# A change to a kernel

A Trainium2 kernel in raw Bass. Each change is traced through the code before it is run; then its result is given, and at the end why.

## The inputs

From the reference program:

~~~python
D_MODEL = 1024
BATCH = 1
SEQ = 512
DEPTH = 1
DEC_BATCH = 1
DEC_SEQ = 32
PAST_LEN = 128
CHUNK = 64
QBLOCK = 128
H_D = 4
DK_D = 64
DV_D = 128
H_R = 4
DK_R = 128
DV_R = 128
MIX_WIDTH = H_D * DV_D + H_R * DV_R
IN_COLS = 2 * H_D * 2 * DK_D + H_D * DV_D + 2 * H_R * DK_R + 2 * H_R * DV_R
N_MEM = 256
H_X = 4
HD_X = D_MODEL // H_X
PEER_HEADS = 8
N_KEYS = 128
N_EXPERTS = N_KEYS * N_KEYS
PEER_TOPK = 16
D_KEY = 256
PEER_BLOCK = 256
EPS = 1e-6
kernel_name = 'hybrid_diffattn_retnet_peer_stream_step'
_drawn_inputs = setup_inputs
def setup_inputs(seed: int = 0) -> dict:
    key = jax.random.key(seed)
    ks = jax.random.split(key, 32)
    nrm = lambda k, shape, s: jax.random.normal(k, shape, jnp.float32) * s
    gain = lambda k, shape: 1.0 + 0.01 * jax.random.normal(k, shape, jnp.float32)
    return {
        'x_prompt': nrm(ks[0], (BATCH, SEQ, D_MODEL), 1.0),
        'x_sample': nrm(ks[1], (DEC_BATCH, DEC_SEQ, D_MODEL), 1.0),
        'mem_prompt': nrm(ks[2], (BATCH, N_MEM, D_MODEL), 1.0),
        'cache_da_k': nrm(ks[3], (DEPTH, DEC_BATCH, PAST_LEN, H_D, 2, DK_D), 1.0),
        'cache_da_v': nrm(ks[4], (DEPTH, DEC_BATCH, PAST_LEN, H_D, DV_D), 1.0),
        'state_ret': nrm(ks[5], (DEPTH, DEC_BATCH, H_R, DK_R, DV_R), 1.0),
        'cache_mem_k': nrm(ks[6], (DEPTH, DEC_BATCH, N_MEM, H_X, HD_X), 1.0),
        'cache_mem_v': nrm(ks[7], (DEPTH, DEC_BATCH, N_MEM, H_X, HD_X), 1.0),
        'g_mix': gain(ks[8], (DEPTH, D_MODEL)),
        'w_in': nrm(ks[9], (DEPTH, D_MODEL, IN_COLS), D_MODEL ** -0.5),
        'lam_q1': nrm(ks[10], (DEPTH, DK_D), 0.1),
        'lam_k1': nrm(ks[11], (DEPTH, DK_D), 0.1),
        'lam_q2': nrm(ks[12], (DEPTH, DK_D), 0.1),
        'lam_k2': nrm(ks[13], (DEPTH, DK_D), 0.1),
        'g_da': gain(ks[14], (DEPTH, H_D, DV_D)),
        'g_ret': gain(ks[15], (DEPTH, H_R, DV_R)),
        'w_out': nrm(ks[16], (DEPTH, MIX_WIDTH, D_MODEL), MIX_WIDTH ** -0.5),
        'g_cross': gain(ks[17], (DEPTH, D_MODEL)),
        'g_mem': gain(ks[18], (DEPTH, D_MODEL)),
        'w_xq': nrm(ks[19], (DEPTH, D_MODEL, D_MODEL), D_MODEL ** -0.5),
        'w_xk': nrm(ks[20], (DEPTH, D_MODEL, D_MODEL), D_MODEL ** -0.5),
        'w_xv': nrm(ks[21], (DEPTH, D_MODEL, D_MODEL), D_MODEL ** -0.5),
        'w_xo': nrm(ks[22], (DEPTH, D_MODEL, D_MODEL), D_MODEL ** -0.5),
        'g_ffn': gain(ks[23], (DEPTH, D_MODEL)),
        'w_pq': nrm(ks[24], (DEPTH, D_MODEL, PEER_HEADS * D_KEY), D_MODEL ** -0.5),
        'peer_k1': nrm(ks[25], (DEPTH, PEER_HEADS, N_KEYS, D_KEY // 2), (D_KEY // 2) ** -0.5),
        'peer_k2': nrm(ks[26], (DEPTH, PEER_HEADS, N_KEYS, D_KEY // 2), (D_KEY // 2) ** -0.5),
        'peer_u': nrm(ks[27], (DEPTH, N_EXPERTS, D_MODEL), D_MODEL ** -0.5),
        'peer_v': nrm(ks[28], (DEPTH, N_EXPERTS, D_MODEL), PEER_HEADS ** -0.5),
        'g_final': gain(ks[29], (D_MODEL,)),
    }
def setup_inputs(seed=0):
    import zlib
    import numpy as np
    out = dict(_drawn_inputs(seed))
    spreads = {}
    factors = {'g_mix': 2.877,
     'lam_q1': 5.719,
     'g_da': 19.953,
     'g_ret': 5.601,
     'g_cross': 8.0,
     'g_mem': 5.785,
     'g_ffn': 29.264,
     'g_final': 34.167,
     'cache_da_k': 7.273,
     'cache_da_v': 8.0}
    for name, (base, spread) in spreads.items():
        noise = np.random.default_rng([zlib.crc32(name.encode()), seed]).standard_normal(out[name].shape)
        drawn = base * np.exp(spread * noise) if base else spread * noise
        out[name] = __import__('jax').numpy.asarray(drawn.astype(out[name].dtype))
    for name, factor in factors.items():
        out[name] = (out[name] * factor).astype(out[name].dtype)
    return out
~~~

## The kernel

This version passes the check below. Parts that the changes do not touch are left out, as marked.

~~~python
from contextlib import ExitStack
import numpy as np
import concourse.bass as bass
from concourse import mybir
ALU = mybir.AluOpType
ACT = mybir.ActivationFunctionType
AX_X = mybir.AxisListType.X
F32 = mybir.dt.float32
F32R = mybir.dt.float32r
BF16 = mybir.dt.bfloat16
U32 = mybir.dt.uint32
P = 128
D = 1024
# ... lines 14 to 24 left out
PH = 8
KEYS = 128
TOPK = 16
# ... lines 28 to 43 left out
HALF_SLOT = {QD: 0, KD: 1, VD: 0, KR: 1, QR: 0, VR: 0, GR: 1}
N_WO = 7 * HEADS
N_XQ = N_WO + C
N_XO = N_XQ + 2 * HEADS
FRONT = N_XO + C
S_QR, S_MK0, S_KR, S_MK1, S_VR, S_GR, S_MV0 = range(7)
S_MV1, S_QD, S_KD, S_VD = range(4)
RAW_SLOT = {QD: S_QD, KD: S_KD, VD: S_VD, QR: S_QR, KR: S_KR, VR: S_VR, GR: S_GR}
XO_SLOT = [4, 5, 2, 3, 0, 1, 2, 3]
# ... lines 53 to 65 stand in the diff
EXP_AFTER = (0, 1, 6, 12, 18)
EARLY = 2
LOW_EVERY = 4.6
ZEROS = 64
ZROW = ND * KEYS * KEYS // (ZEROS * P)
ZW = ZROW // 4
# ... lines 72 to 86 stand in the diff
    def place(self, name, shape, dt=F32):
        at = -(-self.end // 32) * 32
        self.start_of[name] = at
        self.end = at + (2 if dt == BF16 else 4) * int(np.prod(shape[1:]))
        return self.nc.alloc_sbuf_tensor_at(name, shape, dt, offset=at)
class Steps:
    def __init__(self, eng, sem):
        self.eng, self.sem, self.here = eng, sem, 0
    def restart(self):
        self.eng.sem_clear(self.sem)
        self.here = 0
    def link(self, ins):
        ins.then_inc(self.sem, 1)
        self.here += 1
        self.eng.wait_ge(self.sem, self.here)
def encoder_step(nc, d):
    with ExitStack() as whole:
        def sem(name):
            return whole.enter_context(nc.semaphore(name))
# ... lines 106 to 110 left out
        ident = plan.place("ident", [P, P])
# ... lines 112 to 121 left out
        bank = [whole.enter_context(nc.psum_tensor(f"bank{b}", [P, 512], F32)) for b in range(8)]
# ... lines 123 to 159 left out
        chunk_free = sem("chunk_free")
        pk_landed = [sem("pk_landed0"), sem("pk_landed1")]
        sc_ready, sc_taken = sem("sc_ready"), sem("sc_taken")
        dif_ready, gexp_ready, head_ready = sem("dif_ready"), sem("gexp_ready"), sem("head_ready")
        zero_ready, zero_landed = sem("zero_ready"), sem("zero_landed")
        scattered = [sem(f"scattered{t}") for t in range(NTD)]
        act_stored = [sem(f"act_stored{j}") for j in range(GROUP)]
        gate_ready, odd_ready = sem("gate_ready"), sem("odd_ready")
        mixed_high, mixed_low, last_low = sem("mixed_high"), sem("mixed_low"), sem("last_low")
# ... lines 169 to 174 stand in the diff
        samp_ready, shuf_landed = sem("samp_ready"), sem("shuf_landed")
        sact_landed = [sem(f"sact_landed{b}") for b in range(NB)]
        row_landed = [sem(f"row_landed{p}") for p in range(VROWS)]
        row_used = sem("row_used")
        ys_ready, xs_added, sqs_ready, sums_s_ready, rms_s_ready = (
            sem("ys_ready"), sem("xs_added"), sem("sqs_ready"), sem("sums_s_ready"), sem("rms_s_ready"))
        halves = Plan(nc, plan.end)
        hs = [halves.place(n, [P, C, T], F32R) for n in ("h_hi", "h_lo")]
        us01 = [halves.place(n, [P, 2, C, P], F32R) for n in ("u_hi", "u_lo")]
# ... lines 184 to 217 left out
        over_S = Plan(nc, front.start_of["S"])
        h2.append(over_S.place("h2_lo", [P, C, T], F32R))
        assert over_S.end <= front.start_of["st"]
        assert front.end <= ZEROS_AT
        zeros = Plan(nc, ZEROS_AT).place("zeros", [P, ZW])
        first = Plan(nc, halves.end)
        us23 = [first.place(n, [P, 2, C, P], F32R) for n in ("u_hi_2", "u_lo_2")]
        us = [[us01[k][:, q] for q in range(2)] + [us23[k][:, q] for q in range(2)] for k in range(2)]
        late_at = first.end
# ... lines 227 to 232 stand in the diff
        over_w = Plan(nc, plan.start_of["wring"] + 4 * 4 * C * P)
        hx_w = over_w.place("hx_w", [P, 5, T])
        assert over_w.end <= plan.end
        hx = [hx_w[:, c] for c in range(5)] + [sq[:, 0], sq[:, 1], sq_sum[:]]
        ret = Plan(nc, late_at)
        sc = ret.place("sc", [P, PH, 2, NT, KEYS])
        scores_now = ret.place("scores_now", [P, 2, NT, KEYS])
        pk = ret.place("pk", [P, 2, 2, KEYS])
        qpT = ret.place("qpT", [P, 2, T])
        hit = ret.place("hit", [P, NT * TOPK, TOPK])
        same = ret.place("same", [P, TOPK * (PH - 1) * TOPK])
        more = ret.place("more", [P, NTD, TOPK])
        scr = ret.place("scr", [P, TOPK * TOPK])
        cand = ret.place("cand", [P, TOPK, TOPK])
        v16 = ret.place("v16", [P, 2, NT, TOPK])
        i16 = ret.place("i16", [P, 2, NT, TOPK], U32)
        c16 = ret.place("c16", [P, NT, TOPK])
        p16 = ret.place("p16", [P, NT, TOPK], U32)
        keyf = ret.place("keyf", [P, 2, NT, TOPK])
        rank = ret.place("rank", [P, 2, NT * TOPK], U32)
        rankf = ret.place("rankf", [P, 2, NT * TOPK])
        picks = ret.place("picks", [P, 2, NT * TOPK])
        number = ret.place("number", [P, 1])
        tokf = ret.place("tokf", [P, NT])
        at = ret.place("at", [P, NT, TOPK])
        gsum = ret.place("gsum", [P, 2, NT])
        ret.end = max(ret.end, late_at + 56 * 1024)
        gexp = ret.place("gexp", [P, PH, NT, TOPK])
        gate = ret.place("gate", [P, PH, NT, TOPK])
        gidx = ret.place("gidx", [P, PH, NT, TOPK], U32)
        cell = ret.place("cell", [P, PH, NT, TOPK])
        total = ret.place("total", [P, PH, NTD, TOPK])
        assert ret.end <= ZEROS_AT
        picked = Plan(nc, ret.start_of["pk"])
        es = picked.place("es", [P, PH, TOPK])
        eu = picked.place("eu", [P, 2, P], U32)
        au = picked.place("au", [P, 2, P], U32)
        eidx = picked.place("eidx", [P, NB, STEPS], U32)
        aidx = picked.place("aidx", [P, NB, STEPS], U32)
        gk_of = picked.place("gk_of", [P, 2, P])
        gk = picked.place("gk", [P, NB, STEPS])
        sact = picked.place("sact", [P, NB, STEPS])
# ... lines 275 to 278 left out
        after_hs = Plan(nc, halves.start_of["u_hi"] - 4 * NB * D)
        acc = after_hs.place("acc", [P, NB, D])
        rows_late = Plan(nc, plan.end)
        vrow += [rows_late.place(f"vrow{q}", [P, D]) for q in range(ROWS_EARLY, VROWS)]
        assert rows_late.end <= after_hs.start_of["acc"]
# ... lines 284 to 286 left out
        w_lo = late.place("w_lo", [P, RING, ND], F32R)
        aring = [late.place(n, [P, GROUP, ND]) for n in ("a0", "a1")]
        gring = [late.place(n, [P, GROUP, ND]) for n in ("g0", "g1")]
        wf = late.place("wf", [P, 2, ND])
# ... lines 291 to 294 left out
        gate_groups = table_of_gates.rearrange("(g j p t) -> g p j t", j=GROUP, p=P, t=ND)
# ... lines 296 to 298 left out
        xg = over_h.place("xg", [P, C, NG])
        assert over_h.end <= after_hs.start_of["acc"] + 4 * (NB - 1) * D
        block = whole.enter_context(nc.Block())
        def half(h):
            return slice(h * HT, (h + 1) * HT)
        def tile_cols(t):
            return slice(TILES[t][0], TILES[t][0] + TILES[t][1])
        CONSTS = [(ident, "ident"), (ones, "ones"), (eps, "eps"), (gains, "gains"), (par, "par"),
# ... lines 307 to 313 left out
        CROSS_EARLY, CROSS_LAST = list(range(2 * (HEADS - 1))), [2 * HEADS - 2, 2 * HEADS - 1]
# ... lines 315 to 327 left out
        def _(sp):
# ... lines 329 to 337 left out
            def weights(slot, src):
                sp.dma_start(wring[:, slot], src).then_inc(w_landed[slot], 16)
# ... lines 340 to 491 left out
            def load_keys(slot, src):
                sp.dma_start(pk[:, slot], src).then_inc(pk_landed[slot], 16)
# ... lines 494 to 499 left out
            with sp.Fori(0, PH // 2 - 1) as i:
# ... lines 501 to 530 left out
            last = KEYS // GROUP - 1
            def load_acts(g, p):
                sp.dma_start(aring[p][:], d["act"][g].rearrange("j p t -> p j t")[:, :, 0:ND]).then_inc(ag_landed[p], 16)
# ... lines 534 to 536 left out
                load_acts(g, p)
                sp.dma_start(gring[p][:], gate_groups[g]).then_inc(ag_landed[p], 16)
            def weighed_tile(g, j, table, nxt):
                made_low(g, j, False)
                sp.sem_inc(passed, 1)
                weights(j, table[nxt, j])
                sp.wait_ge(w_made, (g - W0) * GROUP + j + 1)
                sp.dma_start(d["act"][g, j], actb[:, j]).then_inc(act_stored[j], 16)
            for j in range(GROUP):
# ... lines 546 to 552 stand in the diff
                    weighed_tile(g, j, d["u"] if g < last else d["v"], g + 1 if g < last else last)
                    if j == 1:
                        if g < last:
                            load_gates(g + 1)
                        if W0 < g <= W0 + 2:
                            for k in range(GROUP):
                                sp.wait_ge(act_stored[k], 16 + 16 * g)
                            load_acts(g - 1, (g - 1 - W0) % 2)
            def second_tiles(q, nxt):
                for j in range(GROUP):
                    sp.wait_ge(low_ready, q * GROUP + (KEYS + j + 1 - POOL_TILES))
                    sp.sem_inc(passed, 1)
                    weights(j, d["v"][nxt, j])
            def group_at(q):
                return last if q == 0 else W0 + q - 1 if q < WEIGHED else q - WEIGHED
            for q in range(WEIGHED):
                second_tiles(q, group_at(q + 1))
                if q == 0:
                    for j in range(GROUP):
                        sp.wait_ge(act_stored[j], 16 + 16 * (KEYS // GROUP))
                if q:
                    sp.wait_ge(w_ready, q * GROUP + GROUP)
                    if q + 2 < WEIGHED:
# ... lines 576 to 582 left out
            with sp.Fori(0, W0 // 2 - 1) as i:
                for r in range(2):
                    second_tiles(i * 2 + (WEIGHED + r), i * 2 + (r + 1))
# ... lines 586 to 593 left out
        def _(pool):
# ... lines 595 to 599 left out
            def low_odd(before):
                for c in range(1, C, 2):
                    pool.wait_ge(hhi_ready, C * before + c + 1)
                    pool.tensor_tensor(hs[1][:, c], mixedT[:, c], hs[0][:, c].bitcast(F32),
                                       ALU.subtract).then_inc(odd_ready, 1)
            def low_mixed(first, chunks, to):
                for k, c in enumerate(chunks):
                    pool.wait_ge(mixed_high, first + k + 1)
                    pool.tensor_tensor(to[1][:, c], mixedT[:, c], to[0][:, c].bitcast(F32),
# ... lines 609 to 628 left out
            low_block(N_XQ + 1, XQ + 1, 1)
            with pool.Fori(0, HEADS) as i:
                for b in range(2):
                    low_block(i * 2 + (N_XQ + 2 + b), XQ + b, b)
            low_mixed(C, CROSS_EARLY, h2)
            for b in range(2, C):
                low_block(N_XO + b, XO_SLOT[b], b % 2)
            for j in range(4):
                low_block(FRONT + j, j, j % 2)
# ... lines 638 to 644 stand in the diff
                    pool.wait_ge(zero_landed, 16 * ZEROS)
# ... lines 646 to 656 stand in the diff
                ).then_inc(scattered[t], 16)
            cells = 0
            for b in range(NPQ - 4, NPQ):
                low_block(FRONT + b, b % 4, b % 2)
                if b >= NPQ - 2:
                    for n in range(cells, cells + EARLY):
                        scatter(n)
                    cells += EARLY
            for j in range(POOL_TILES):
                low_block(FRONT + NPQ + j, j, j)
                for n in range(cells, cells + EARLY):
                    scatter(n)
                cells += EARLY
# ... lines 670 to 676 stand in the diff
                    out=vrow[n % VROWS][:], out_offset=None,
                    in_=d["v"].rearrange("g j k c n -> (g j k) (c n)"),
                    in_offset=bass.IndirectOffsetOnAxis(ap=eidx[:, b, j:j + 1], axis=0),
                ).then_inc(row_landed[n % VROWS], 16)
            def gather_activation(b, j):
                pool.indirect_dma_start(
                    out=sact[:, b, j:j + 1], out_offset=None,
                    in_=d["act"].rearrange("g j p (t one) -> (g j p t) one", one=1),
# ... lines 685 to 710 stand in the diff
            assert not cells
        @block.tensor
        def _(pe):
            def norm_sums(k, n):
                pe.wait_ge(sq_used, C * (k + 1) + 2)
                if k:
                    pe.wait_ge(rms_ready, k)
                if n == T:
                    pe.matmul(bank[6][:, 0:HT], ones[:], sq_sum[:, 0:HT], start=True, stop=True)
# ... lines 720 to 731 left out
            def chunk_normed(k, before, c):
                if c % 2:
                    pe.wait_ge(odd_ready, C // 2 * before + (c + 1) // 2)
# ... lines 735 to 739 left out
            def product(out, slot, c, h, first, last, of=hs):
                return passes(out, us[0][slot][:, c], us[1][slot][:, c], of[0][:, c, half(h)],
                              of[1][:, c, half(h)], first, last)
            def as_normed(outs, slot, k, before, done):
                for c in range(C):
                    chunk_normed(k, before, c)
# ... lines 746 to 749 left out
            def as_split(outs, slot, before, done, of, free=False):
                for c in range(C):
                    pe.wait_ge(xl_ready, before + c + 1)
                    for h in range(2):
                        m = product(outs[h][:, 0:HT], slot, c, h, c == 0, c == C - 1, of)
# ... lines 755 to 765 left out
            def turn_values(taken, free):
                pe.wait_ge(in_taken, taken)
                pe.wait_ge(in_taken, free)
                for t in range(NT):
                    rows = TILES[t][1]
                    out = bank[0][:, t * P:(t + 1) * P] if t < 4 else bank[1][0:rows, 0:P]
                    m = pe.transpose(out, vT[:, tile_cols(t)], ident[:])
# ... lines 773 to 787 left out
            def scores(i, t):
# ... lines 789 to 793 left out
                for m_ in range(2):
                    ps = slice(DK * m_, DK * m_ + DK)
# ... lines 796 to 804 left out
            def turn(i, t):
# ... lines 806 to 810 left out
                if t < 4:
                    for k in range(t + 1):
                        m = pe.transpose(bank[4][:, k * P:(k + 1) * P], S[:, t % 2, 0, k * P:(k + 1) * P], ident[:])
                else:
                    pe.transpose(bank[4][:, 0:rows], S[0:rows, 0, 0, 0:PAST], ident[0:rows, 0:rows])
                    m = pe.transpose(bank[4][0:TS, P:P + rows], S[0:rows, 0, 0, PAST:PAST + TS],
                                     ident[0:rows, 0:rows])
# ... lines 818 to 830 left out
            def sums(src, ready_sem, value, done):
                pe.wait_ge(ready_sem, value)
                pe.matmul(bank[6][:, 0:HT], ones[:], src[:, 0:HT], start=True, stop=True)
                pe.matmul(bank[7][:, 0:HT], ones[:], src[:, HT:T], start=True, stop=True).then_inc(done, 1)
            def mixer_turn(i, last):
# ... lines 836 to 861 left out
                for t in range(NT):
                    rows = TILES[t][1]
                    out = bank[0][:, t * P:(t + 1) * P] if t < 4 else bank[1][0:rows, 0:P]
                    m = pe.transpose(out, krT[:, tile_cols(t)], ident[:])
# ... lines 866 to 887 left out
                for t in range(NT):
# ... lines 889 to 891 left out
                    if t:
                        before = st[:, t - 1] if t < 4 else st_in[:]
                        m = pe.matmul(out, before, qs[:, q0:q0 + rows], start=False, stop=True)
# ... lines 895 to 915 left out
            def output_unit(n, taken, done, b, slot, h, chunks, last_ready, of):
                halves_ready(b + n)
                pe.wait_ge(taken, b * 2 + (h + 1))
                for c in chunks:
                    if c in last_ready:
                        pe.wait_ge(last_low, last_ready[c])
                    m = product(bank[h][:, 0:HT], slot, c, h, c == 0, c == C - 1, of)
                if C - 1 in chunks:
                    m.then_inc(done, 1)
            def output_projection(n, taken, done, begun, last_ready, of):
                for b in range(2):
                    for h in range(2):
                        chunks = [c for c in range(C) if b or c not in begun]
                        output_unit(n, taken, done, b, b, h, chunks, last_ready, of)
                with pe.Fori(0, C // 2 - 1) as i:
                    for slot in range(2):
                        for h in range(2):
                            output_unit(n, taken, done, i * 2 + (2 + slot), slot, h, range(C), {}, of)
            MIXED_READY = {c: k + 1 for k, c in enumerate(MIXED_LAST)}
            CROSS_READY = {c: k + 3 for k, c in enumerate(CROSS_LAST)}
# ... lines 936 to 955 left out
            def cross_head(i, last):
                def xscores(t):
# ... lines 958 to 964 left out
                    src = mkT if t < 4 else cmk
                    for c in range(2):
                        m = pe.matmul(bank[2 + t % 2][0:rows, 0:MEM], xqT[:, c, tile_cols(t)], src[:, c],
                                      start=c == 0, stop=c == 1)
                    m.then_inc(xs_ready, 1)
                def xturn(t):
# ... lines 971 to 975 left out
                    for k in range(2):
                        m = pe.transpose(bank[4][:, k * P:k * P + rows], E[0:rows, t % 2, k * P:(k + 1) * P],
                                         ident[0:rows, 0:rows])
                    m.then_inc(xt_ready, 1)
                def xvalues(t):
# ... lines 981 to 988 left out
                    src = mv if t < 4 else cmv
                    for b in range(2):
                        o = bank[5 + t % 2][:, b * P:b * P + rows]
                        for k in range(2):
                            m = pe.matmul(o, src[:, k, b * P:(b + 1) * P], eT[:, k * P:k * P + rows],
# ... lines 994 to 1058 left out
            with pe.Fori(0, PH // 2 - 2) as i:
                two_heads(i + 1, False, False)
            two_heads(PH // 2 - 1, False, True)
# ... lines 1062 to 1073 left out
            pe.wait_ge(sc_taken, 1 + PH)
            for j in range(GROUP):
                first_products(0, j, True)
            with pe.Fori(0, KEYS // GROUP - U1_GROUPS) as i:
                for j in range(GROUP):
                    first_products(i + U1_GROUPS, j, False)
            def weighed(b, s, last):
                return passes(bank[b][:, 0:ND], us[0][s][:, b], us[1][s][:, b], w_hi[:, s, 0:ND], w_lo[:, s],
                              False, last)
            def opened(b):
                pe.matmul(bank[b][:, 0:TP], us[0][0][:, b], w_hi[:, 0], start=True, stop=False)
                pe.matmul(bank[b][:, 0:ND], us[0][0][:, b], w_lo[:, 0], start=False, stop=False)
                return pe.matmul(bank[b][:, 0:ND], us[1][0][:, b], w_hi[:, 0, 0:ND], start=False, stop=False)
            def second_ready(x):
                pe.wait_ge(low_ready, x + (KEYS + 1 - POOL_TILES))
# ... lines 1089 to 1094 left out
            second_ready(0)
            for b in (4, 5, 6, 7, 0, 1, 2, 3):
                if b == 0:
                    pe.wait_ge(unit_taken, 4 + 2 * (NPQ + KEYS))
                m = opened(b)
            m.then_inc(unit_done, 2)
            for j in range(1, GROUP):
                second_products(0, j)
            with pe.Fori(0, KEYS // GROUP - 2) as i:
# ... lines 1104 to 1114 stand in the diff
            second_ready(KEYS - 1)
            for b in range(C):
                weighed(b, 2, False)
                weighed(b, 3, True).then_inc(y_ready, 1)
            pe.wait_ge(y_taken, 1)
            pe.wait_ge(row_used, NROWS)
            for c in range(C):
                m = pe.matmul(bank[0][:, c * NG:(c + 1) * NG], acc[:, NB - 1, c * P:(c + 1) * P], fold[:],
                              start=True, stop=True)
# ... lines 1124 to 1130 left out
            for c in range(C):
                m = pe.matmul(bank[1][:, 0:NG], ones[:], sq_s[:, c], start=c == 0, stop=c == C - 1)
# ... lines 1133 to 1138 left out
        def _(act):
            def squares(chunk, src, n, parity):
                act.wait_ge(sq_used, chunk + 1)
                act.activation(sq[:, parity, 0:n], src, ACT.Square).then_inc(sq_ready, 1)
# ... lines 1143 to 1166 left out
            def high_mixed(c, to=hs):
                act.activation(to[0][:, c], mixedT[:, c], ACT.Copy).then_inc(mixed_high, 1)
            def output_highs(k, taken, done, blocks, to):
                for m in range(C):
# ... lines 1171 to 1174 left out
                    act.activation(to[0][:, m], xT[:, m], ACT.Copy, scale=gains[:, k, m:m + 1]).then_inc(xh_ready, 1)
# ... lines 1176 to 1193 left out
            def unit(n, dst, src, fn=ACT.Copy, scale=1.0):
                act.wait_ge(in_done, n)
                act.activation(dst, src, fn, scale=scale).then_inc(in_taken, 1)
# ... lines 1197 to 1381 left out
            def gate_exp(unit):
                act.wait_ge(dif_ready, unit + 1)
                mine = gexp[:, slice(*EXP_HEADS[unit])].rearrange("p h t k -> p (h t k)")
                act.activation(mine, mine, ACT.Exp).then_inc(gexp_ready, 1)
            def two_heads(i, first, last):
                for j in range(2):
                    for s in range(2):
# ... lines 1389 to 1399 left out
                        if first and b == 0:
                            roots(NORM_FFN, T)
                            for rows, t in ((slice(0, P), slice(0, NT - 1)), (slice(0, TS), slice(NT - 1, NT))):
# ... lines 1403 to 1418 left out
            with act.Fori(0, PH // 2 - 2) as i:
                two_heads(i + 1, False, False)
            gate_exp(0)
            two_heads(PH // 2 - 1, False, True)
# ... lines 1423 to 1447 left out
            groups(g, KEYS // GROUP - 1 - g)
            def w_high(x, s, p):
                act.wait_ge(wf_ready, x + (1 - WEIGHED * GROUP))
                act.activation(w_hi[:, s, 0:ND], wf[:, p], ACT.Copy).then_inc(whi_ready, 1)
            def w_high_made(x):
                q, j = x // GROUP, x % GROUP
                if q == 0:
                    act.wait_ge(w_made, (WEIGHED - 1) * GROUP + j + 1)
                else:
                    act.wait_ge(ag_landed[(q - 1) % 2], 16 * ((q - 1) // 2) + 16)
                src = actb[:, j, 0:ND] if q == 0 else aring[(q - 1) % 2][:, j]
                act.activation(w_hi[:, j, 0:ND], src, ACT.Copy).then_inc(whi_ready, 1)
            g = KEYS // GROUP - 1
# ... lines 1461 to 1463 left out
            act.activation(w_hi[:, 0, ND:TP], iota[:, 0:TP - ND], ACT.Copy, scale=0.0)
# ... lines 1465 to 1467 left out
            for q in range(WEIGHED):
                for j in range(GROUP):
                    next_high(q + KEYS // GROUP, j)
                    x = q * GROUP + j + 2
                    if x < WEIGHED * GROUP:
# ... lines 1473 to 1475 left out
            with act.Fori(0, W0 - 1) as i:
                for j in range(GROUP):
                    next_high(i + (KEYS // GROUP + WEIGHED), j)
                    w_high(i * GROUP + (WEIGHED * GROUP + j + 2), (j + 2) % RING, j % 2)
            next_high(2 * KEYS // GROUP - 1, 0)
            for j in range(2):
                w_high(KEYS - 2 + j, 2 + j, j)
# ... lines 1483 to 1494 left out
            act.activation(rms[:, TP:T], bank[1][:, 0:NG], ACT.Sqrt, scale=1.0 / D,
                           bias=eps[:, 0:1]).then_inc(rms_s_ready, 1)
        @block.vector
        def _(dve):
            step = Steps(dve, vec)
            def add_squares(chunk, n, parity):
                dve.wait_ge(sq_ready, chunk + 1)
                dve.tensor_tensor(sq_sum[:, 0:n], sq_sum[:, 0:n], sq[:, parity, 0:n], ALU.add).then_inc(sq_used, 1)
# ... lines 1503 to 1505 left out
            def normed(k, src, dst, n):
                dve.wait_ge(rms_ready, k + 1)
                step.link(dve.reciprocal(rms[:, 0:n], rms[:, 0:n]))
                for c in range(C):
                    dve.scalar_tensor_tensor(out=dst[:, c], in0=src[:, c], scalar=gains[:, k, c:c + 1],
# ... lines 1511 to 1513 left out
            def normed_halves(k, before):
                dve.wait_ge(rms_ready, k + 1)
                step.link(dve.reciprocal(rms[:], rms[:]))
                def low_half(c):
                    dve.wait_ge(hhi_ready, C * before + c + 1)
# ... lines 1519 to 1527 left out
            def low_last(c, high, to):
                dve.wait_ge(mixed_high, high)
                dve.tensor_tensor(to[1][:, c], mixedT[:, c], to[0][:, c].bitcast(F32),
# ... lines 1531 to 1540 left out
            for m in range(2):
                a = dve.tensor_tensor_reduce(out=lam_in[:, 2 * m], in0=lam_in[:, 2 * m], in1=lam_in[:, 2 * m + 1],
                                             scale=1.0, scalar=0.0, op0=ALU.mult, op1=ALU.add,
# ... lines 1544 to 1548 left out
            step.link(dve.tensor_scalar(lam[:, 0:1], lam[:, 0:1], -LAM_INIT, None, ALU.add))
# ... lines 1550 to 1553 left out
            def mixer_turn(i, last):
# ... lines 1555 to 1557 left out
                def biased(t):
# ... lines 1559 to 1562 left out
                    for m in range(2):
                        a = dve.scalar_tensor_tensor(out=S[0:rows, t % 2, m, 0:keys], in0=far,
                                                     scalar=hp[0:rows, SLOPE8:SLOPE8 + 1],
                                                     in1=bank[2 + m][0:rows, 0:keys], op0=ALU.mult, op1=ALU.add)
                    a.then_inc(s_taken, 1)
                    dve.wait_ge(s_taken, i * NT + (t + 2))
                    step.link(dve.tensor_reduce(mx[0:rows, t % 2], S[0:rows, t % 2, :, 0:keys], AX_X, ALU.max))
                    dve.tensor_scalar(nmx[0:rows, t % 2], mx[0:rows, t % 2], -DK ** -0.5, None,
                                      ALU.mult).then_inc(max_ready, 1)
                def combined(t):
# ... lines 1573 to 1580 left out
                    dve.scalar_tensor_tensor(out=s0, in0=s1, scalar=r[:, 1:2], in1=s0, op0=ALU.mult,
                                             op1=ALU.add).then_inc(a_ready, 1)
# ... lines 1583 to 1609 left out
                for t in range(1, 4):
                    step.link(dve.scalar_tensor_tensor(out=st[:, t], in0=st[:, t - 1],
                                                       scalar=hp[:, GAMMA_L:GAMMA_L + 1],
                                                       in1=bank[4][:, t * P:(t + 1) * P], op0=ALU.mult, op1=ALU.add))
                dve.scalar_tensor_tensor(out=st[:, 4], in0=st_in[:], scalar=hp[:, GAMMA_LS:GAMMA_LS + 1],
                                         in1=bank[7][:, 0:P], op0=ALU.mult, op1=ALU.add).then_inc(st_ready, 1)
# ... lines 1616 to 1620 left out
                for h in range(2):
                    a = dve.scalar_tensor_tensor(out=ro[:, half(h)], in0=bank[6 + h][:, 0:HT], scalar=-1.0 / P,
                                                 in1=ro[:, half(h)], op0=ALU.mult, op1=ALU.add)
# ... lines 1624 to 1637 left out
            def low_of_x(k, highs, c, to):
                dve.wait_ge(xh_ready, highs + c + 1)
                dve.scalar_tensor_tensor(out=to[1][:, c], in0=xT[:, c], scalar=gains[:, k, c:c + 1],
                                         in1=to[0][:, c].bitcast(F32), op0=ALU.mult,
                                         op1=ALU.subtract).then_inc(xl_ready, 1)
            def residual(k, done, taken, highs, to):
                for b in range(C):
                    for h in range(2):
                        dve.wait_ge(done, 2 * b + h + 1)
                        x = xT[:, b, half(h)]
                        dve.tensor_tensor(x, bank[h][:, 0:HT], x, ALU.add).then_inc(taken, 1)
                    for c in ([b - 1] if b else []) + ([b] if b == C - 1 else []):
                        low_of_x(k, highs, c, to)
# ... lines 1651 to 1662 left out
            def cross_head(i, last):
                step.restart()
                def xmax(t):
                    rows = TILES[t][1]
                    dve.wait_ge(xs_ready, i * NT + (t + 1))
                    step.link(dve.tensor_reduce(xm[0:rows, t % 2:t % 2 + 1], bank[2 + t % 2][0:rows, 0:MEM],
                                                AX_X, ALU.max))
# ... lines 1670 to 1697 left out
            for k, c in enumerate(CROSS_LAST):
# ... lines 1699 to 1711 left out
            def top16(vals, idx, src, spare):
                step.link(dve.max(vals[:, 0:8], src))
                step.link(dve.max_index(idx[:, 0:8], vals[:, 0:8], src))
                step.link(dve.match_replace(spare, vals[:, 0:8], src, FLOOR))
                step.link(dve.max(vals[:, 8:16], spare))
                step.link(dve.max_index(idx[:, 8:16], vals[:, 8:16], spare))
            step.link(dve.tensor_tensor_reduce(out=scr[:, 0:P], in0=ident[:], in1=iota[:], scale=1.0, scalar=0.0,
                                               op0=ALU.mult, op1=ALU.add, accum_out=number[:]))
            for t in range(NT):
                step.link(dve.tensor_scalar(tokf[:, t:t + 1], number[:], float(t * P), None, ALU.add))
# ... lines 1722 to 1731 left out
            def top_head(p):
# ... lines 1733 to 1735 left out
                for s in range(2):
                    for t in range(NT):
                        rows = TILES[t][1]
                        top16(v16[0:rows, s, t], i16[0:rows, s, t], scores_now[0:rows, s, t], scr[0:rows, 0:KEYS])
                        yield 1.8
                for t in range(NT):
                    rows = TILES[t][1]
                    step.link(dve.tensor_tensor(cand[0:rows],
                                                v16[0:rows, 0, t][:, :, None].to_broadcast([rows, TOPK, TOPK]),
                                                v16[0:rows, 1, t][:, None, :].to_broadcast([rows, TOPK, TOPK]),
                                                ALU.add))
# ... lines 1747 to 1751 left out
                dve.tensor_tensor(gexp[:, p], c16[:], c16[:, :, 0:1].to_broadcast([P, NT, TOPK]), ALU.subtract)
                dve.tensor_copy(keyf[:], i16[:])
                step.link(dve.tensor_scalar(rank[:, 1], of_p, TOPK - 1, None, ALU.bitwise_and))
                step.link(dve.tensor_copy(rankf[:], rank[:]))
                yield 1.2
                for s in range(2):
                    step.link(dve.tensor_tensor(hit[:], rankf[:, s][:, :, None].to_broadcast([P, NT * TOPK, TOPK]),
                                                iota[:, 0:TOPK][:, None, :].to_broadcast([P, NT * TOPK, TOPK]),
                                                ALU.is_equal))
                    h4 = hit[:].rearrange("p (t k) a -> p t k a", t=NT)
                    step.link(dve.tensor_tensor(h4, h4, keyf[:, s][:, :, None, :].to_broadcast([P, NT, TOPK, TOPK]),
                                                ALU.mult))
                    step.link(dve.tensor_reduce(picks[:, s], hit[:], AX_X, ALU.add))
                    yield 4.6
                step.link(dve.scalar_tensor_tensor(out=cell[:, p].rearrange("p t k -> p (t k)"), in0=picks[:, 0],
                                                   scalar=float(KEYS), in1=picks[:, 1], op0=ALU.mult, op1=ALU.add))
                step.link(dve.scalar_tensor_tensor(out=at[:], in0=cell[:, p], scalar=float(ND),
                                                   in1=tokf[:][:, :, None].to_broadcast([P, NT, TOPK]),
                                                   op0=ALU.mult, op1=ALU.add))
                step.link(dve.tensor_copy(gidx[:, p], at[:]))
                yield 0.8
            def gates_of(unit):
                dve.wait_ge(gexp_ready, unit + 1)
                mine, n = slice(*EXP_HEADS[unit]), EXP_HEADS[unit][1] - EXP_HEADS[unit][0]
                step.link(dve.tensor_reduce(gsum[:, 0:n], gexp[:, mine], AX_X, ALU.add))
                step.link(dve.reciprocal(gsum[:, 0:n], gsum[:, 0:n]))
                step.link(dve.tensor_tensor(gate[:, mine].rearrange("p h t k -> p (h t) k"),
                                            gexp[:, mine].rearrange("p h t k -> p (h t) k"),
                                            gsum[:, 0:n].rearrange("p h t -> p (h t)")[:, :, None].to_broadcast(
                                                [P, n * NT, TOPK]), ALU.mult))
                yield 1.1
                for p in range(*EXP_HEADS[unit]):
                    if not p:
                        step.link(dve.tensor_copy(total[:, p], gate[:, p, 0:NTD]))
                    else:
                        shape = [P, TOPK, p, TOPK]
                        pairs = same[:, 0:TOPK * p * TOPK].rearrange("p (s h k) -> p s h k", s=TOPK, h=p)
                        for t in range(NTD):
# ... lines 1790 to 1793 left out
                            step.link(dve.tensor_reduce(more[:, t], pairs.rearrange("p s h k -> p s (h k)"), AX_X,
                                                        ALU.add))
                            yield 3 * (0.27 * p + 0.1)
                        step.link(dve.tensor_tensor(total[:, p], gate[:, p, 0:NTD], more[:], ALU.add))
# ... lines 1798 to 1803 left out
            for p in range(PH):
                step.restart()
                for n, cost in enumerate(top_head(p)):
# ... lines 1807 to 1818 left out
                    assert waiting is None and lows <= GROUP * EXP_AFTER[unit] + 4
                    dve.sem_inc(dif_ready, 1)
                    waiting, unit = unit, unit + 1
            step.restart()
            for rows, t, of in SPARSE:
                step.link(dve.tensor_copy(es[rows], cell[rows, :, t]))
                ef = es[rows].rearrange("p h k -> p (h k)")
                step.link(dve.tensor_copy(eu[rows, of], ef))
                step.link(dve.tensor_scalar(ef, ef, float(T), float(t * P), ALU.mult, ALU.add))
# ... lines 1828 to 1833 stand in the diff
            for rows, t, of in SPARSE:
                step.link(dve.tensor_copy(gk_of[rows, of].rearrange("p (h k) -> p h k", h=PH), gate[rows, :, t]))
            dve.sem_inc(samp_ready, 1)
            while lows % GROUP:
                work(LOW_EVERY)
            late_low = lows
            with dve.Fori(0, W0 - late_low // GROUP) as i:
                for j in range(GROUP):
                    low(i * GROUP + (late_low + j), j)
            def weigh(n):
# ... lines 1844 to 1846 left out
                dve.tensor_tensor(actb[:, j, 0:ND], actb[:, j, 0:ND], gring[g % 2][:, j], ALU.mult).then_inc(w_made, 1)
            for n in range(W0 * GROUP, KEYS):
# ... lines 1849 to 1851 left out
            def weights_of(x):
                q, j, p = x // GROUP, x % GROUP, (x // GROUP - 1) % 2
                if q == 0:
                    if j < RING - 1:
                        weigh(KEYS - (RING - 1) + j)
                    src = actb[:, j, 0:ND]
                elif q < WEIGHED:
                    dve.wait_ge(ag_landed[p], 16 * ((q - 1) // 2) + 16)
                    src = aring[p][:, j]
                else:
                    if j == 0:
                        dve.wait_ge(ag_landed[p], 32 * ((q - WEIGHED) // 2) + (32 + 16 * ((WEIGHED - p) // 2)))
                    src = wf[:, j % 2]
                    dve.tensor_tensor(src, aring[p][:, j], gring[p][:, j], ALU.mult).then_inc(wf_ready, 1)
                low(KEYS + x, j)
# ... lines 1867 to 1877 stand in the diff
                if n:
                    dve.wait_ge(row_used, n)
                if j == 0:
                    dve.tensor_scalar(acc[:, b], vrow[q][:], sact[:, b, 0:1], None, ALU.mult).then_inc(row_used, 1)
                else:
                    dve.scalar_tensor_tensor(out=acc[:, b], in0=vrow[q][:], scalar=sact[:, b, j:j + 1], in1=acc[:, b],
                                             op0=ALU.mult, op1=ALU.add).then_inc(row_used, 1)
            step.restart()
            rows = 0
            for x in range(KEYS):
                weights_of(x)
                while rows < NROWS and ROW_FROM + rows * ROW_EVERY <= x:
                    add_row(rows)
                    rows += 1
            assert rows == NROWS
            for b in range(C):
                dve.wait_ge(y_ready, b + 1)
                dve.tensor_tensor(xT[:, b, 0:TP], bank[b][:, 0:TP], xT[:, b, 0:TP], ALU.add).then_inc(y_taken, 1)
# ... lines 1896 to 1899 left out
            dve.tensor_tensor(xT[:, :, TP:T], bank[0][:, 0:C * NG].rearrange("p (c t) -> p c t", c=C),
                              xT[:, :, TP:T], ALU.add).then_inc(xs_added, 1)
            dve.wait_ge(rms_ready, NORM_FINAL + 1)
            step.link(dve.reciprocal(rms4[:], rms4[:]))
            for t in range(TP // P):
                dve.tensor_scalar(diag[:, t], ident[:], rms4[:, t:t + 1], None, ALU.mult).then_inc(diag_ready, 1)
# ... lines 1906 to 1908 left out
            step.link(dve.tensor_tensor(yT[:, :, TP:T], xg[:], rms[:, TP:T][:, None, :].to_broadcast([P, C, NG]), ALU.mult))
# ... lines 1910 to 1913 left out
def kernel(**inputs):
# ... lines 1915 to 1925 left out
    host = {
# ... lines 1927 to 1936 left out
        "w_pq": chunked(a["w_pq"][0]).reshape(PH // 2, 4, P, C, P),
        "keys": np.stack([a["peer_k1"][0], a["peer_k2"][0]], 1).transpose(0, 3, 1, 2).reshape(
            PH // 2, 2, P, 2, KEYS),
# ... lines 1940 to 1944 left out
        "u": a["peer_u"][0].reshape(KEYS // GROUP, GROUP, KEYS, C, P).transpose(0, 1, 4, 3, 2),
        "v": a["peer_v"][0].reshape(KEYS // GROUP, GROUP, KEYS, C, P),
# ... lines 1947 to 1961 left out
    host.update({
        "ident": np.eye(P), "ones": np.ones((P, P)), "iota": np.broadcast_to(r, (P, P)),
# ... lines 1964 to 1974 left out
    scratch = {"act": (KEYS // GROUP, GROUP, P, T), "gates": (NCHUNK, P, KEYS // GROUP, GROUP * CTOK)}
# ... lines 1976 to 1995 left out
~~~

## The check

Each version is built for the chip and then run in the instruction-level simulator with its race detector on. The run must end, and the outputs must be finite and agree with the reference within bounds. A version can fail by a data race, a semaphore race, a deadlock, NaN or inf, wrong values, a read of memory that it has not written, or a refusal by the build. The simulator fills memory that was never written with NaN and refuses most reads of bytes that still belong to an earlier tile. The race detector takes semaphore waits and drains, with what follows from them, as order. Queue order serves between TensorE's matmuls and transposes, except in the row-tile case below; on another engine it does not order a compute instruction's write after an earlier compute instruction's read, whatever the distance. It also counts as data races, when nothing orders them, two engines on one PSUM bank and 32-partition quadrant, reads included; two matmuls from different row tiles of one tiling mode into one bank and quadrant; and two Pool instructions in which different Q7 cores both read or both write the same 16 partitions, the cores being counted from each operand's start partition. A wait on an engine's compute instruction covers its earlier compute instructions. Most reads of SBUF or PSUM bytes last written under another tensor's name are refused, padding included.

## Change 1, to the kernel above

~~~diff
--- before.py
+++ after.py
@@ -53,13 +53,19 @@
 XO_TURN = [HEADS + 5, HEADS + 5] + [2 * HEADS + 3] * 4 + [2 * HEADS + 4] * 2
 PQ_TURN = [2 * HEADS + 4, 2 * HEADS + 4, 2 * HEADS + 5, 2 * HEADS + 5]
 GROUP = 4
-CTOK = 32
+CTOK = 16
 NG = TS
-ND = 384
-NTD = ND // P
+ND = 400
+NTD = -(-ND // P)
 NCHUNK = ND // CTOK
-BATCH_OF = tuple((0, row) for row in range(0, P, NG)) + ((1, 0),)
+ROWS3 = ND % P
+PACK = P // ROWS3
+SLOTS_OF = (TOPK,) * (NTD - 1) + (TOPK // PACK,)
+BATCH_OF = ((0, ROWS3, NG - ROWS3),) + tuple((0, row, NG) for row in range(NG, P, NG)) + ((1, 0, NG),)
 NB = len(BATCH_OF)
+ROWS_OF = [(b, j) for b, (_, _, n) in enumerate(BATCH_OF) for j in range(n)]
+COL_OF = [ND + row - ROWS3 for _, row, _ in BATCH_OF[:-1]]
+SHUFFLES = sum(3 * (P // n) for _, _, n in BATCH_OF)
 SPARSE = ((slice(0, P), NT - 2, 0), (slice(0, NG), NT - 1, 1))
 U1_GROUPS = 1
 EXP_HEADS = ((0, 1), (1, 2), (2, 4), (4, 6), (6, 8))
@@ -72,15 +78,14 @@
 ZEROS_AT = (229368 - 4 * ZW) // 32 * 32
 NPQ = 2 * PH
 RING = 4
-WEIGHED = 6
+WEIGHED = 4
 W0 = KEYS // GROUP - WEIGHED
 POOL_TILES = U1_GROUPS * GROUP
-KG = P // NG
-STEPS = P // KG
+STEPS = NG
 VROWS, ROWS_EARLY = 11, 8
-NROWS = NB * STEPS
-ROW_FROM = 11
-ROW_EVERY = (KEYS - 1 - ROW_FROM) / NROWS
+NROWS = len(ROWS_OF)
+ROW_FROM = 8
+ROW_EVERY = (KEYS - 4 - ROW_FROM) / NROWS
 class Plan:
     def __init__(self, nc, start):
         self.nc, self.end, self.start_of = nc, start, {}
@@ -169,6 +174,7 @@
         wf_ready, whi_ready = sem("wf_ready"), sem("whi_ready")
         ag_landed = [sem("ag_landed0"), sem("ag_landed1")]
         gu_landed, w_made = [sem("gu_landed0"), sem("gu_landed1")], sem("w_made")
+        packed = sem("packed")
         w_ready, y_ready, y_taken = sem("w_ready"), sem("y_ready"), sem("y_taken")
         low_ready = sem("low_ready")
         diag_ready, spread_ready, xg_ready = sem("diag_ready"), sem("spread_ready"), sem("xg_ready")
@@ -227,6 +233,7 @@
         spare = Plan(nc, plan.start_of["wring"] + 4 * 4 * C * P)
         actb = spare.place("actb", [P, GROUP, T])
         fold = spare.place("fold", [P, NG])
+        fold_few = spare.place("fold_few", [P, NG - ROWS3])
         sq_s = spare.place("sq_s", [P, C, NG])
         rms4 = spare.place("rms4", [P, TP // P])
         assert spare.end <= plan.end
@@ -546,7 +553,7 @@
                 first_tile(W0 - 1, j, d["u"], W0, False)
                 if j == 1:
                     for t in range(NTD):
-                        sp.wait_ge(scattered[t], 16 * PH * TOPK)
+                        sp.wait_ge(scattered[t], 16 * PH * SLOTS_OF[t])
                     load_gates(W0)
             for g in range(W0, last + 1):
                 for j in range(GROUP):
@@ -638,7 +645,13 @@
             with pool.Fori(0, NPQ // 4 - 2) as i:
                 for j in range(4):
                     low_block(i * 4 + (FRONT + 4 + j), j, j % 2)
-            CELLS = [(p, t, k) for p in range(PH) for t in range(NTD) for k in range(TOPK)]
+            CELLS = [(p, t, k) for p in range(PH) for t in range(NTD) for k in range(SLOTS_OF[t])]
+            def pack(p):
+                for m in range(1, PACK):
+                    to, src = slice(m * ROWS3, (m + 1) * ROWS3), slice(m * SLOTS_OF[-1], (m + 1) * SLOTS_OF[-1])
+                    for tile in (gidx, total):
+                        pool.dma_start(tile[to, p, NTD - 1, 0:SLOTS_OF[-1]],
+                                       tile[0:ROWS3, p, NTD - 1, src]).then_inc(packed, 16)
             def scatter(n):
                 p, t, k = CELLS[n]
                 if n == 0:
@@ -646,11 +659,15 @@
                 if k == 0:
                     if t == 0:
                         pool.wait_ge(head_ready, p + 1)
+                        pack(p)
+                    if t == NTD - 1:
+                        pool.wait_ge(packed, 16 * 2 * (PACK - 1) * (p + 1))
                     if p:
-                        pool.wait_ge(scattered[t], 16 * TOPK * p)
+                        pool.wait_ge(scattered[t], 16 * SLOTS_OF[t] * p)
                     before = p * NTD + t - 2
                     if before >= 0:
-                        pool.wait_ge(scattered[before % NTD], 16 * TOPK * (before // NTD + 1))
+                        q, r = before // NTD, before % NTD
+                        pool.wait_ge(scattered[r], 16 * SLOTS_OF[r] * (q + 1))
                 pool.indirect_dma_start(
                     out=gate_cells, out_offset=bass.IndirectOffsetOnAxis(ap=gidx[:, p, t, k:k + 1], axis=0),
                     in_=total[:, p, t, k:k + 1], in_offset=None,
@@ -670,7 +687,7 @@
             for n in range(cells, len(CELLS)):
                 scatter(n)
             def gather_row(n):
-                b, j = n // STEPS, n % STEPS
+                b, j = ROWS_OF[n]
                 if n >= VROWS:
                     pool.wait_ge(row_used, n - VROWS + 1)
                 pool.indirect_dma_start(
@@ -685,26 +702,26 @@
                     in_offset=bass.IndirectOffsetOnAxis(ap=aidx[:, b, j:j + 1], axis=0),
                 ).then_inc(sact_landed[b], 16)
             pool.wait_ge(samp_ready, 1)
-            for k in range(KG):
-                to, src = slice(NG * k, NG * k + NG), slice(STEPS * k, STEPS * k + STEPS)
-                for b, (of, row) in enumerate(BATCH_OF):
-                    rows = slice(row, row + NG)
-                    pool.dma_start(eidx[to, b], eu[rows, of, src]).then_inc(shuf_landed, 16)
-                    pool.dma_start(gk[to, b], gk_of[rows, of, src]).then_inc(shuf_landed, 16)
-                    pool.dma_start(aidx[to, b], au[rows, of, src]).then_inc(shuf_landed, 16)
-            pool.wait_ge(shuf_landed, 16 * KG * 3 * NB)
+            for b, (of, row, n) in enumerate(BATCH_OF):
+                rows = slice(row, row + n)
+                for k in range(P // n):
+                    to, src = slice(n * k, n * k + n), slice(n * k, n * k + n)
+                    pool.dma_start(eidx[to, b, 0:n], eu[rows, of, src]).then_inc(shuf_landed, 16)
+                    pool.dma_start(gk[to, b, 0:n], gk_of[rows, of, src]).then_inc(shuf_landed, 16)
+                    pool.dma_start(aidx[to, b, 0:n], au[rows, of, src]).then_inc(shuf_landed, 16)
+            pool.wait_ge(shuf_landed, 16 * SHUFFLES)
             for t in range(NTD):
-                pool.wait_ge(scattered[t], 16 * PH * TOPK)
+                pool.wait_ge(scattered[t], 16 * PH * SLOTS_OF[t])
             for n in range(ROWS_EARLY):
                 gather_row(n)
             for j in range(GROUP):
                 pool.wait_ge(act_stored[j], 16 + 16 * (KEYS // GROUP))
-            for j in range(STEPS):
-                gather_activation(0, j)
-            cells = [(b, j) for b in range(1, NB) for j in range(STEPS)]
+            cells = list(ROWS_OF)
+            for _ in range(BATCH_OF[0][2]):
+                gather_activation(*cells.pop(0))
             pool.wait_ge(unit_done, 4 + 2 * (NPQ + KEYS))
             for n in range(ROWS_EARLY, NROWS):
-                for _ in range(1 + (n % 8 == 0)):
+                for _ in range(1 + (n % 6 == 0)):
                     if cells:
                         gather_activation(*cells.pop(0))
                 gather_row(n)
@@ -1104,11 +1121,12 @@
                 for j in range(GROUP):
                     second_products(i + 1, j)
             last = KEYS // GROUP - 1
-            pe.wait_ge(row_used, (NB - 1) * STEPS)
+            pe.wait_ge(row_used, NROWS - NG)
             for c in range(C):
                 for b in range(NB - 1):
-                    pe.matmul(bank[c][:, ND + b * NG:ND + (b + 1) * NG], acc[:, b, c * P:(c + 1) * P], fold[:],
-                              start=False, stop=False)
+                    n = BATCH_OF[b][2]
+                    pe.matmul(bank[c][:, COL_OF[b]:COL_OF[b] + n], acc[:, b, c * P:(c + 1) * P],
+                              fold[:] if n == NG else fold_few[:], start=False, stop=False)
             second_products(last, 0)
             second_products(last, 1)
             second_ready(KEYS - 2)
@@ -1828,6 +1846,7 @@
                 step.link(dve.tensor_scalar(ef, ef, number[rows], None, ALU.add))
                 step.link(dve.tensor_copy(au[rows, of], ef))
             dve.tensor_reduce(fold[:], ident[:].rearrange("p (k t) -> p t k", t=NG), AX_X, ALU.add)
+            dve.tensor_reduce(fold_few[:], ident[:].rearrange("p (k t) -> p t k", t=NG - ROWS3), AX_X, ALU.add)
             while lows < GROUP * EXP_AFTER[waiting] + 2:
                 work(LOW_EVERY)
             finished(waiting)
@@ -1867,11 +1886,12 @@
                 dve.wait_ge(whi_ready, x + 1)
                 dve.tensor_tensor(w_lo[:, j], src, w_hi[:, j, 0:ND].bitcast(F32), ALU.subtract).then_inc(w_ready, 1)
             def gate_weights(b):
-                dve.wait_ge(shuf_landed, 16 * KG * 3 * NB)
-                dve.wait_ge(sact_landed[b], 16 * STEPS)
-                step.link(dve.tensor_tensor(sact[:, b], gk[:, b], sact[:, b], ALU.mult))
+                n = BATCH_OF[b][2]
+                dve.wait_ge(shuf_landed, 16 * SHUFFLES)
+                dve.wait_ge(sact_landed[b], 16 * n)
+                step.link(dve.tensor_tensor(sact[:, b, 0:n], gk[:, b, 0:n], sact[:, b, 0:n], ALU.mult))
             def add_row(n):
-                b, j, q = n // STEPS, n % STEPS, n % VROWS
+                b, j, q = *ROWS_OF[n], n % VROWS
                 if j == 0:
                     gate_weights(b)
                 dve.wait_ge(row_landed[q], 16 * (n // VROWS) + 16)
~~~

### Trace

1. The diff, hunk by hunk.
- Constants: ND 384→400, CTOK 32→16, NTD 3→4. New ROWS3=16, PACK=8, SLOTS_OF=(16,16,16,2). `BATCH_OF` becomes (0,16,16),(0,32,32),(0,64,32),(0,96,32),(1,0,32), so NB=5. `ROWS_OF` has 16+4·32=144 entries, COL_OF=[400,416,448,480], and SHUFFLES=3·(8+4·4)=72.
- WEIGHED 6→4 (W0=28), STEPS=32, NROWS=144, ROW_FROM=8, ROW_EVERY=116/144.
- New semaphore `packed`; new SBUF tile `fold_few` [P,16] in `spare`.
- The SP wait on `scattered` uses SLOTS_OF.
- Pool: `pack(p)`, the scatter waits, `gather_row` indices, the shuffles, and the pacing of `gather_activation` (`n % 6`, with 16 first).
- PE: the fold matmuls into `bank[c]` at COL_OF, with `row_used` ≥ 112.
- DVE: the `fold_few` reduce, `gate_weights` and `add_row` indices.

2. Do the constants still tile the gate table? The scratch holds 25·128·32·64 = 6,553,600 elements, and 128·128·400 is the same. ZROW = 400·16384/8192 = 800 and ZW = 200. ZEROS_AT = 228568//32·32 = 228544, and 228544+800 = 229344 stays below the 229368 the code uses. The sizes agree.

3. Space. `total` grows by 512 B, `more` by 64 B, the four a/g rings by 256 B each, `wf` by 128 B and `w_lo` by 256 B. The start and asserts of `late` are left out, so its total cannot be formed. In `spare`, the sum is 8704+128+64+1024+16 = 9936 B, against `hx_w` at 5·544·4 = 10880 B, which starts at the same address and is asserted to fit `plan.end`. That fits.

4. `fold_few` occupies bytes 8832–8896 of that region. Could it hit a live chunk of `hx`? Those bytes lie in the fifth chunk, 8704–10880, the same chunk in which `fold` is already written at this point. DVE writes all 16 columns before any `add_row`. PE reads it only after `pe.wait_ge(row_used, NROWS - NG)`, and a wait on DVE's later instruction covers this earlier one. fold_few[p,t] is 1 where p%16 = t. Order and content hold.

5. `pack(p)`. It runs after `pool.wait_ge(head_ready, p + 1)`. For m=1 it copies partitions 0..15, slots 2..3 of tile 3 to partitions 16..31, slots 0..1. For m=7 it copies slots 14..15 to partitions 112..127. Sources lie in partitions 0..15 and destinations from 16 up, so no two copies overlap. Each head makes 14 copies, and `packed` is awaited at 16·14·(p+1): 224 for p=0, 1792 for p=7. `pack(p+1)` is issued after that wait, so no later increment can fill an earlier count. The scatter at t=3 reads only after the wait. DVE's pair comparison is partly left out (lines 1790 to 1793), so whether it rereads `gidx` cannot be settled here.

6. Can one packed scatter repeat a destination? Partition 16m+r holds slot 2m+k of token 384+r, and one head's slots name distinct experts. The Trainium skill's DMA page says indices must be unique within one indirect scatter; here they are. Across heads, `scattered[t]` ≥ 16·SLOTS_OF[t]·p orders them: 16·2·7 = 224 for the last head at t=3.
For p=1, t=0: before=2, r=2, q=0, the wait is 256, and sixteen scatters give 256. For t=3: r=1, q=p, which is already issued. These waits are satisfiable.

7. Shuffles. For b=0, eight moves place slots 16k..16k+15 of rows 16..31 on partitions 16k..16k+15, columns 0:16. For the others, four moves of 32 do the same job. The count is 72 DMAs, awaited at 16·72 by Pool and DVE. Columns 16..31 of batch 0 are never written; `gate_weights` and the gathers stop at n=16, so they are never read.

8. Fold columns: 400..415, 416..447, 448..479, 480..511. `opened` starts `bank[b][:,0:TP]` with `w_hi[:,0]`, whose 400:512 is zeroed from `iota[:,0:112]`. The widths match 16, 32, 32, 32. The `ag_landed` values with WEIGHED=4: q=4 has p=1 and waits 48 = 16+32; q=5 has p=0 and waits 64 = 16+16+32. Consistent with the printed formula; some of the loads are in left-out lines.

9. The row pipeline. Does Pool issue the activations early enough for DVE? First the semaphores:
`pool.wait_ge(row_used, n - VROWS + 1)` comes before row n once n ≥ 11.
`add_row` at j=0 calls `gate_weights(b)`, which has `dve.wait_ge(sact_landed[b], 16 * n)`.
Each `gather_activation(b, j)` adds 16 to `sact_landed[b]`.
Pool's queue is in order; a blocked wait holds everything behind it.

10. First trips. `for _ in range(BATCH_OF[0][2])` pops 16 cells, all of batch 0, so `sact_landed[0]` can reach 256, the value awaited. Rows 0..7 are already issued. At n=8, one pop, (1,0); row 8 needs no wait. At n=11 `row_used` ≥ 1 is met after row 0. At n=12 two pops. At n=26 the wait is 16, met by row 15, still batch 0. Through n=26 nothing blocks.

11. Middle trip, n=27. The wait is `row_used` ≥ 27−11+1 = 17, so DVE must have added row 16. `ROWS_OF[16]` = (1,0), so j=0 and `gate_weights(1)` waits for 16·32 = 512. Pops up to and including n=27: 20 iterations (8..27), plus extras at 12, 18 and 24, makes 23. All 23 belong to batch 1, cells (1,0)..(1,22). `sact_landed[1]` tops out at 23·16 = 368.
Pool stands at `row_used` ≥ 17 with the other nine gathers behind it. DVE stands at `sact_landed[1]` ≥ 512 with `row_used` at 16. Neither can move.

12. Could anything else issue the nine gathers? `gather_activation` is called only in the 16-pop loop and inside this loop, both printed. Does the old pacing confirm the arithmetic? There batch 1 began at row 32, reached by n=43. By then 36+5 = 41 pops had followed the first 32, more than the needed 32. The shorter batch 0 moves batch 1's start up by sixteen rows, while its 32 gathers still begin at n=8; `n % 6` adds too little.

13. Last trips would be fine in count: 136 iterations pop at least the 128 remaining cells, so `assert not cells` passes at build. The totals balance; only the order fails.

14. Forecast. The cycle of step 11 holds on every schedule, since it depends on counts and in-order queues alone. Left-out lines (`late` space, the counting behind the `lows` assert, the pair comparison) could in principle fail earlier, but no printed line shows it. The expected end is Pool and DVE waiting on each other at row 16.

Verdict before the run: it deadlocks (chance of passing: 4 in 100).

### Result

The version deadlocked.

~~~text
DeadlockException: Deadlock detected!
simulate(): machine quiescent with 7 timeline(s) still parked — deadlock:
  Core 0: DVE waits for PL, PL waits for DVE.
  The program has branches, so an instruction said to be still to come may never run.
  Core 0: DVE is stuck at I-12301 (TensorTensor, kernel.py:1892): sact_landed1 (Sem222) is 368 and must be >= 512. PL I-3113 (DMACopy, kernel.py:699) would add 16, but comes 3 instructions after I-3109, where PL is stuck; 8 more instructions would add to it.
  Core 0: PL is stuck at I-3109 (RegisterMove, just before kernel.py:693): row_used (Sem237) is 16 and must be >= 17. DVE I-12305 (TensorScalarPtr, kernel.py:1901) would add 1, but comes 2 instructions after I-12301, where DVE is stuck; 127 more instructions would add to it.
  Core 0: ACT is stuck at I-9220 (Activation, kernel.py:1469): wf_ready (Sem204) is 6 and must be >= 7. DVE I-12306 (TensorTensor, kernel.py:1884) would add 1, but comes 3 instructions after I-12301, where DVE is stuck; 105 more instructions would add to it.
  Core 0: SP is stuck at I-1174 (EventSemaphore, just before kernel.py:346): low_ready (Sem215) is 146 and must be >= 147. DVE I-12308 (TensorTensor, kernel.py:1742) would add 1, but comes 4 instructions after I-12301, where DVE is stuck; 105 more instructions would add to it.
  Core 0: PE is stuck at I-7475 (RegisterAlu, just before kernel.py:746): low_ready (Sem215) is 146 and must be >= 147. DVE I-12308 (TensorTensor, kernel.py:1742) would add 1, but comes 4 instructions after I-12301, where DVE is stuck; 105 more instructions would add to it.
~~~

## Trying a fix

Step 11 found this cycle: DVE at `sact_landed1` 368 of 512, Pool at `row_used` 16 of 17. Twelve gathers are missing ahead of row 27, counting from the 20 that one pop per iteration gives. The first burst, shortened to `BATCH_OF[0][2]`, must supply them.

~~~diff
--- before.py
+++ after.py
@@ -718,5 +718,5 @@
                 pool.wait_ge(act_stored[j], 16 + 16 * (KEYS // GROUP))
             cells = list(ROWS_OF)
-            for _ in range(BATCH_OF[0][2]):
+            for _ in range(STEPS):
                 gather_activation(*cells.pop(0))
             pool.wait_ge(unit_done, 4 + 2 * (NPQ + KEYS))
~~~

With 32 early pops, batch 1 has 16 gathers issued beforehand. Without counting extras, the totals for batches 1 to 4 before rows 27, 59, 91 and 123 are 36, 68, 100 and 132 (capped at the 128 available), against 32, 64, 96 and 128 needed. The pool list still empties. The additional early writes fall in `sact`, already in use there. The main risk is a later fault in values or the final folds, which the stopped run never reached. Chance of passing: 86 in 100.

The patched version passed the check.

The patched version passed, in the simulator and not on a chip, so none of the faults that the check covers showed beyond row 16. The patch cures the fault: it issues the missing gathers before the wait that needed them. It gives up 16 gathers' place among the row loads, moving them ahead of the `unit_done` wait.

## Why change 1 failed

In-order programs on two engines decide the case: everything that the consumer demands at a batch's first row must be issued before the producer's wait for that row. `gate_weights` demands a whole batch, while `pool.wait_ge(row_used, n - VROWS + 1)` lets Pool run only eleven rows ahead.

Before the change all batches had 32 rows, and the first burst of 32 left a full batch of rows in which to prefetch the next.

A chip would hang too: the Trainium skill's page on debugging hangs names unsatisfiable semaphore waits as a cause.

The trace in hindsight. The forecast was right, and step 11 decided it. Not mentioned: batch 2 was short as well, its gate at n = 59 following 52 + 8 = 60 pops where batches 1 and 2 together need 64 (not run); the patched version has 76 there. The build's success settles the space left open in step 3. The patched version leaves `pack`, the scatter waits and `fold_few` unchanged, so the question that step 5 left open closes for the simulator. Steps 3, 5 and 8 leaned partly on left-out lines; steps 3 and 5 said so, and step 8 noted it for the loads.

To carry over. When a change alters the size, order or pacing of batches that one engine prefetches in order behind a ring-reuse wait, count, at each batch's first row, the gathers issued before that wait against the number the consumer demands.
